# A change to a kernel

A Trainium2 kernel in raw Bass. Each change is traced through the code before it is run; then its result is given, and at the end why.

## The inputs

From the reference program:

~~~python
D_MODEL = 2048
BATCH = 1
SEQ = 256
DEPTH = 1
N_META = 16
CONV_CH = D_MODEL
CONV_WIDTH = 31
GLA_HEADS = 4
GLA_DK = D_MODEL // 2 // GLA_HEADS
GLA_DV = D_MODEL // GLA_HEADS
GLA_GATE_RANK = 16
GLA_TAU = 16.0
GLA_CHUNK = 64
PEER_HEADS = 8
PEER_NKEYS = 128
PEER_N = PEER_NKEYS * PEER_NKEYS
PEER_DK = 256
PEER_TOPK = 16
PEER_TOKEN_BLOCK = 128
EPS = 1e-6
COL_CONV = 2 * CONV_CH
COL_Q = GLA_HEADS * GLA_DK
COL_K = GLA_HEADS * GLA_DK
COL_V = GLA_HEADS * GLA_DV
COL_R = GLA_HEADS * GLA_DV
COL_A = GLA_GATE_RANK
COL_MERGE = 2 * D_MODEL
COL_TOTAL = COL_CONV + COL_Q + COL_K + COL_V + COL_R + COL_A + COL_MERGE
N_MEM = 256
N_MIXERS = 2
EXPAND = 2
INNER = EXPAND * D_MODEL
XA_HEADS = 4
XA_WIDTH = INNER // 4
XA_DIM = XA_WIDTH // XA_HEADS
MIX_WIDTH = INNER - XA_WIDTH
DN_HEAD_DIM = 128
DN_V_HEADS = MIX_WIDTH // DN_HEAD_DIM
DN_QK_HEADS = DN_V_HEADS // 2
DN_QK_WIDTH = DN_QK_HEADS * DN_HEAD_DIM
DN_CONV = 4
DN_CHUNK = 64
SB_HEAD_DIM = 128
SB_BLOCK = 128
def setup_inputs(seed=0):
    out = dict(first_inputs(seed))
    for name, value in second_inputs(seed + 1).items():
        if name != "x":
            out[name + "_2"] = value
    return out
def setup_inputs(seed=0):
    import zlib
    import numpy as np
    out = dict(_drawn_inputs(seed))
    spreads = {}
    factors = {'conv_ln_g': 2.966,
     'conv_ln_b': 3.087,
     'gla_norm_g': 3.449,
     'norm_g_2': 3.802,
     'mem_norm_g_2': 8.0,
     'xa_q_norm_g_2': 8.0,
     'xa_k_norm_g_2': 8.0,
     'dn_out_norm_g_2': 6.136}
    for name, (base, spread) in spreads.items():
        noise = np.random.default_rng([zlib.crc32(name.encode()), seed]).standard_normal(out[name].shape)
        drawn = base * np.exp(spread * noise) if base else spread * noise
        out[name] = __import__('jax').numpy.asarray(drawn.astype(out[name].dtype))
    for name, factor in factors.items():
        out[name] = (out[name] * factor).astype(out[name].dtype)
    return out
~~~

## The kernel

This version passes the check below. Parts that the changes do not touch are left out, as marked.

~~~python
import itertools
import math
from contextlib import ExitStack, contextmanager
import concourse.bass as bass
from concourse import mybir
F32 = mybir.dt.float32
U32 = mybir.dt.uint32
ALU = mybir.AluOpType
ACT = mybir.ActivationFunctionType
AX = mybir.AxisListType
ds = bass.ds
P = 128
D = 2048
KT = D // P
TX = 256
NM = 16
T = NM + TX
MT = TX // P
EPS = 1e-6
PW = 256
RING = 4
# ... lines 22 to 30 left out
C_V = C_K + GH * GDK
C_R = C_V + GH * GDV
C_A = C_R + GH * GDV
C_MERGE = C_A + GRANK
QKT = GH * GDK // P
GC = 128
GTAU = 16.0
# ... lines 38 to 44 stand in the diff
CQKV = 2 * KH * DH + VH * DH
C_AB = CQKV
C_XQ = CQKV + 2 * VH
B_AT = 32
AB = B_AT + VH
XH, XD = 4, 256
C_Z = C_XQ + XH * XD
# ... lines 52 to 64 left out
def build(nc, a, out):
# ... lines 66 to 85 left out
    with outer:
        def tensor(name, shape, dt=F32):
            return outer.enter_context(nc.sbuf_tensor(name, shape, dt))
        PS = outer.enter_context(nc.psum_tensor("PS", [P, BANKS, BANK], F32))
        ring = tensor("ring", [P, RING, KT, PW])
        ident = tensor("ident", [P, P])
        ones = tensor("ones", [P, P])
        iota = tensor("iota", [P, NKEY])
# ... lines 94 to 98 left out
        idx = tensor("idx", [P, MT * PH, PTOP], U32)
# ... lines 100 to 105 left out
        def load_turn(sp, source, i, g0):
            for s in range(RING):
                sp.wait_ge(tile_ready, TPP * (g0 + s + 1) + i * TPI)
                sp.dma_start(ring[:, s, :, :], source(s, i)).then_inc(slot_loaded[s], 16)
        def panels(w, first):
            return lambda s, i: w[first + s + i * RING]
        wout_panel, wq_panel = panels(a["w_out"], 0), panels(a["peer_wq"], 0)
        G_WO, G_WQ, G_DN = 0, 8, 16
        WQ_END = TPI + TPP * G_DN
        def spot(at, *shape):
            return shaped(mem[:, at:at + math.prod(shape)], shape)
        def ring_spot(at, *shape):
            return shaped(ring_f[:, at:at + math.prod(shape)], shape)
        ring_f = ring[:, :, :, :].rearrange("p s k n -> p (s k n)")
# ... lines 120 to 131 left out
        wslot = ring_spot(0, FS, KT, P)
# ... lines 133 to 141 left out
        keyT, grow = spot(31488, 2 * PH, P), spot(33536, D)
# ... lines 143 to 153 left out
        ks_f = [ring_spot(10240 + half * TRI, TRI) for half in range(2)]
        attS, vm = ring_spot(10240 + 2 * TRI, GH, GC), ring_spot(10752 + 2 * TRI, KT, NM)
        caus, stat = ring_spot(11008 + 2 * TRI, GC), ring_spot(11136 + 2 * TRI, 2, TX)
        assert 11136 + 2 * TRI + 2 * TX <= 4 * 4096
# ... lines 158 to 165 left out
        with phase() as c:
# ... lines 167 to 181 left out
            with nc.Block() as block:
                @block.sync
                def _(sp):
# ... lines 185 to 207 left out
                    for s in range(RING):
                        sp.wait_ge(tile_fin, LATE - 3 if s == 0 else NF)
                        sp.dma_start(ring[:, s, :, :], wout_panel(s, 0)).then_inc(slot_loaded[s], 16)
                    sp.wait_ge(tap_in, 32)
                @block.gpsimd
                def _(pool):
# ... lines 214 to 218 left out
                    nc.gpsimd.iota(iota[:, :], [[1, NKEY]], base=0, channel_multiplier=0,
# ... lines 220 to 428 left out
                def _(act):
                    at = [2 * KT]
                    def evict_to(upto):
                        for n in range(at[0], upto):
# ... lines 433 to 436 left out
                            if kind == "k":
                                nc.scalar.activation(kq[:, t, :], src[:, 0:T], ACT.Copy).then_inc(kq_out, 1)
                            elif kind == "q":
                                nc.scalar.activation(kq[:, NT + t, NM:T], src[:, 0:TX], ACT.Copy).then_inc(kq_out, 1)
                            elif kind == "v":
                                nc.scalar.activation(vm[:, t, :], src[:, 0:NM], ACT.Copy).then_inc(v_out, 1)
                                nc.scalar.activation(vT[:, t, :], src[:, NM:T], ACT.Copy).then_inc(v_out, 1)
# ... lines 444 to 459 left out
                    def kt_evict(n, L):
                        act.wait_ge(kt_done, n + 1)
                        nc.scalar.activation(kdt[0:L, :, :], PS[0:L, 0:2, :].rearrange("p b (t n) -> p (b t) n", n=P),
                                             ACT.Copy).then_inc(kt_out, 1)
                    def vt_evict(n, L):
                        act.wait_ge(vt_done, n + 1)
                        nc.scalar.activation(vt[0:L, :, :], PS[0:L, 0:4, :], ACT.Copy).then_inc(vt_out, 1)
# ... lines 467 to 474 left out
                    def o_evict(n):
                        act.wait_ge(o_inv, n + 1)
                        for h in range(GH):
                            nc.scalar.activation(o_tok[:, h, :], PS[:, h, :], ACT.Copy, scale=rsn[:, 1, h:h + 1]).then_inc(o_out, 1)
# ... lines 479 to 488 left out
                    nc.scalar.activation(scale_of[:, NM:T], PS[:, 1, 0:TX], ACT.Copy).then_inc(scale_ready, 1)
# ... lines 490 to 495 left out
                    nc.scalar.activation(alT, PS[0:GRANK, 0, 0:T], ACT.Copy).then_inc(al_out, 1)
# ... lines 497 to 556 left out
                def _(dve):
# ... lines 558 to 735 left out
                    evict_to(82)
                    out_evict(0)
                    evict_to(84)
                    o_inverse(1)
                    evict_to(86)
                    out_evict(1)
# ... lines 742 to 751 stand in the diff
        assert 20736 + US * GU + KU * TX <= 27392
        def xn_t(k):
# ... lines 754 to 768 stand in the diff
        turnk, turnw, dots = spot(33536, MT, 2, P), spot(34048, MT, P), spot(34304, MT, P)
        first, second = spot(34560, OS, NKEY), spot(34560 + OS * NKEY, OS, NKEY)
        assert 31488 + 2 * CU <= 33280 and 34560 + 2 * OS * NKEY <= MEM
        Vg = spot(22272, GS, CG)
        Vd = spot(22272 + GS * CG, VS, CD)
        assert 22272 + GS * CG + VS * CD <= 30464
# ... lines 775 to 778 left out
        kx_dram = nc.dram_tensor("memory_keys", (P, XH * XD // P, TX), F32).ap()
        vx_dram = nc.dram_tensor("memory_values", (P, MT, XH * XD), F32).ap()
        mem_dram = nc.dram_tensor("memory_turned", (P, KT, TX), F32).ap()
        pick_dram = nc.dram_tensor("second_keys", (MT, P, P), F32).ap()
# ... lines 783 to 787 left out
        keys, ex, den, rden, negmax = piece(MT, 2, P), piece(HN, PTOP), piece(HN), piece(HN), piece(HN)
        best = spot(34048, HN, PTOP)
        ssf, rs2, ssp, ssm, pidx = piece(11, MT), piece(2, MT), piece(MT, 8), piece(2, MT), piece(1)
        spare = spot(20736, P)
        assert _o[0] <= 31488
        _o[0] = 27392
        sw2, cand, cand2 = piece(2, NKEY), piece(PTOP * PTOP), piece(PTOP * PTOP)
# ... lines 795 to 800 left out
        assert _o[0] <= 29440
        LOWEST = -3.0e38
        LINKS = 20
        WS = 5
        wts = ring[:, :, :, :].rearrange("p s k n -> p (s k n)")[:, 0:WS * KT * P].rearrange("p (s k n) -> p s k n", k=KT, n=P)
        wt_in = [sem(f"wt_in{s}") for s in range(WS)]
# ... lines 807 to 813 stand in the diff
                return range(0)
            if s < PTOP:
                return range(s * NPG // PTOP, (s + 1) * NPG // PTOP)
# ... lines 817 to 825 stand in the diff
             exp_ready, found, den_ready, u_used, gelu_ready, w_ready, kv_taken, it_done, it_out, hot_chain, hot_act,
             h_spilled, h_back, mem_spilled, mem_back, kvc_done, kv_spilled, u_done, u_out, keys_spilled, oh_made, pk_done, picked,
             hp_done, hp_ready, tw_done, tw_out, pidx_ready,
             hot_dve, hot_pool, oh_used, w_done,
             w_out, vd_used, vg_used, y_dense, y_added, f_squares, f_roots, y_ready, f_chain, f_by_row, nt_done,
             nt_out, pool_step, dve_step, pe_step) = (sem("p_" + n) for n in (
# ... lines 832 to 844 left out
            u_in = [sem(f"u_in{s}") for s in range(US)]
            vg_in = [sem(f"vg_in{s}") for s in range(GS)]
            vd_in = [sem(f"vd_in{s}") for s in range(VS)]
            ut_in = [sem(f"ut_in{s}") for s in range(UT)]
            oh_in = [sem(f"oh_in{s}") for s in range(PG)]
            wkv_in = [sem(f"wkv_in{s}") for s in range(2)]
            with nc.Block() as block:
                @block.sync
                def _(sp):
# ... lines 854 to 858 left out
                    sp.dma_start(mem_dram, memT).then_inc(mem_spilled, 16)
# ... lines 860 to 863 left out
                    for i in range(NKEY):
                        if i == MT:
                            sp.wait_ge(sc_done, PH)
                        if i >= UT:
                            sp.wait_ge(u_done, i - UT + 1)
                        sp.dma_start(Ut[i % UT], a["peer_ud"][i]).then_inc(ut_in[i % UT], 16)
                        if i == 122:
                            sp.wait_ge(found, HN)
                            sp.dma_start(pick_dram.rearrange("m t k -> t m k"), keys[:, :, 1, :]).then_inc(keys_spilled, 16)
                    def second_keys(g):
                        if g >= PG:
                            sp.wait_ge(pk_done, g - PG + 1)
                        sp.dma_start(oh[:, g % PG, :, :],
                                     pick_dram[g // NPG, 4 * (g % NPG):4 * (g % NPG) + 4, :].unsqueeze(0).broadcast_to([P, 4, P])
                                     ).then_inc(oh_in[g % PG], 16)
                    def kv_out(p):
                        sp.wait_ge(kv_taken, 2 * (p + 1))
                        to = kx_dram[:, 2 * p:2 * p + 2, :] if p < NKV // 2 else vx_dram[:, :, (p - NKV // 2) * PW:(p - NKV // 2 + 1) * PW]
                        sp.dma_start(to, kv_stage).then_inc(kv_spilled, 16)
                    sp.wait_ge(keys_spilled, 16)
                    for g in range(PG):
                        second_keys(g)
# ... lines 886 to 902 stand in the diff
                    sp.wait_ge(u_used, HN * PTOP)
                    for i in range(NKEY):
                        if i == VS:
                            sp.dma_start(h_tok, h_dram).then_inc(h_back, 16)
                        if i == 2 * VS:
                            sp.wait_ge(w_out, MT * P // 4)
                            sp.dma_start(kx, kx_dram).then_inc(kx_in, 16)
                        if i >= VS:
                            sp.wait_ge(vd_used, i - VS + 1)
                        sp.dma_start(Vd[:, i % VS, :], a["peer_vd"][i * P:(i + 1) * P, :]).then_inc(vd_in[i % VS], 16)
# ... lines 913 to 916 left out
                    for s in range(WS):
                        sp.wait_ge(vd_used, min(16 * (s + 1), NKEY - VS))
                        sp.wait_ge(vg_used, HN * PTOP - (6 if s == 0 else 2))
                        sp.dma_start(wts[:, s, :, :], a["dn_tiles"][48 + s]).then_inc(wt_in[s], 16)
                    sp.wait_ge(vg_used, HN * PTOP)
                    sp.dma_start(vx, vx_dram).then_inc(vx_in, 16)
                @block.gpsimd
                def _(pool):
                    for n in range(HN):
# ... lines 926 to 928 left out
                        for j in range(PTOP):
                            at = n * PTOP + j
                            if at >= US:
                                pool.wait_ge(u_used, at - US + 1)
                                pool.sem_inc(pool_step, 1)
                            nc.gpsimd.indirect_dma_start(
                                Ug[:, at % US, :], None, a["peer_ug"],
                                bass.IndirectOffsetOnAxis(ap=idx[:, n, j:j + 1], axis=0)).then_inc(u_in[at % US], 16)
                            for g in pick_groups(at):
                                pool.wait_ge(oh_in[g % PG], 16 * (g // PG + 1))
                                pool.wait_ge(pidx_ready, 1)
                                x = oh[:, g % PG, :, :].rearrange("p q k -> p (q k)")
                                nc.gpsimd.tensor_scalar(x, x, pidx, None, ALU.is_equal).then_inc(oh_made, 1)
                    pool.wait_ge(u_used, HN * PTOP)
                    for n in range(HN):
                        for j in range(PTOP):
                            at = n * PTOP + j
                            if at == GS:
                                pool.wait_ge(it_out, 1)
                                for x in range(HOT0 + 3, MT * P, 4):
                                    m, t = divmod(x, P)
                                    pool.wait_ge(oh_used, x - OS + 1)
                                    nc.gpsimd.tensor_scalar(second[:, x % OS, :], iota[:, :], turnk[:, m, 1, t:t + 1], None,
                                                            ALU.is_equal).then_inc(hot_pool, 1)
                            if at >= GS:
                                pool.wait_ge(vg_used, at - GS + 1)
                                pool.sem_inc(pool_step, 1)
                            nc.gpsimd.indirect_dma_start(
                                Vg[:, at % GS, :], None, a["peer_vg"],
                                bass.IndirectOffsetOnAxis(ap=idx[:, n, j:j + 1], axis=0)).then_inc(vg_in[at % GS], 16)
                @block.tensor
                def _(pe):
# ... lines 961 to 978 left out
                    for p in range(2 * RING):
                        s = p % RING
                        pe.wait_ge(slot_loaded[s], 16 * (G_WO // RING + 1 + p // RING))
                        for m in range(MT):
# ... lines 983 to 985 left out
                            for k in range(KT):
                                last = nc.tensor.matmul(PS[:, n % 4, 0:PW], mixT[:, k, m * P:(m + 1) * P], ring[:, s, k, :],
# ... lines 988 to 994 left out
                    def score_products(h):
# ... lines 996 to 1001 left out
                        for m in range(MT):
                            for side in range(2):
                                last = nc.tensor.matmul(PS[:, 4 + h % 2, (2 * m + side) * NKEY:(2 * m + side + 1) * NKEY],
                                                        q2T[:, h % 2, side, m * P:(m + 1) * P], keyT[:, side * PH + h, :],
                                                        start=True, stop=True)
                        last.then_inc(sc_done, 1)
                    for h in range(PH):
                        s = h % RING
                        pe.wait_ge(slot_loaded[s], 16 * (G_WQ // RING + 1 + h // RING))
                        for side in range(2):
# ... lines 1012 to 1016 left out
                            for k in range(KT):
# ... lines 1018 to 1022 left out
                                last = nc.tensor.matmul(PS[:, n % 4, 0:TX], ring[:, s, k, side * P:(side + 1) * P], xn_t(k),
# ... lines 1024 to 1027 left out
                    score_products(PH - 1)
                    for i in range(NKEY):
                        pe.wait_ge(ut_in[i % UT], 16 * (i // UT + 1))
                        if i < BANKS_U:
                            pe.wait_ge(q_out, 2 * PH - 3 + i)
                        else:
                            pe.wait_ge(u_out, MT * (i - 3))
                        for k in range(KU):
                            last = nc.tensor.matmul(PS[:, i % BANKS_U, 0:TX], Ut[i % UT][:, k * P:(k + 1) * P], xnD[:, k, :],
                                                    start=(k == 0), stop=(k == KU - 1))
                        last.then_inc(u_done, 1)
                    pe.wait_ge(found, HN)
                    pe.wait_ge(sc_out, 2 * PH)
# ... lines 1041 to 1043 left out
                                                       ident[:, :])
                    last.then_inc(it_done, 1)
                    def pick_products(g):
                        m, t = divmod(4 * g, P)
                        pe.wait_ge(oh_made, g + 1)
                        if g < PB:
                            pe.wait_ge(u_out, MT * NKEY)
# ... lines 1051 to 1058 stand in the diff
                        if n == 0:
                            pe.wait_ge(mem_back, 16 * (UT + 1))
                            pe.wait_ge(it_out, 1)
                        elif r == 0:
                            pe.wait_ge(kv_taken, 2 * p)
                        pe.wait_ge(wkv_in[n % 2], 16 * (n // 2 + 1))
                        for side in range(2):
                            half = slice(side * P, (side + 1) * P)
                            for kk in range(2):
                                k, w = 2 * r + kk, wkv[:, n % 2, kk, :]
                                x, y = (w[:, half], mem_t(k)) if p < NKV // 2 else (mem_t(k)[:, half], w)
                                last = nc.tensor.matmul(PS[:, KVB[side], 0:PW], x, y, start=(k == 0), stop=(k == KT - 1))
                        last.then_inc(kvc_done, 1)
# ... lines 1072 to 1079 left out
                    def scatter(n):
                        if n % 4 == 0 and n >= 8:
                            pe.wait_ge(w_out, n // 4 - 1)
                        if n < HOT0:
                            pe.wait_ge(hot_act, n + 1)
                        else:
                            pe.wait_ge(hot_dve, n - HOT0 + 1)
                            if n % 4 == 2:
                                pe.wait_ge(hot_act, HOT0 + (n - HOT0) // 4 + 1)
                            elif n % 4 == 3:
                                pe.wait_ge(hot_pool, (n - HOT0) // 4 + 1)
                        nc.tensor.matmul(PS[:, 6 + (n // 4) % 2, (n % 4) * P:(n % 4 + 1) * P], second[:, n % OS, :],
                                         first[:, n % OS, :], start=True, stop=True).then_inc(oh_used, 1)
                    def dense(i, m):
                        pe.wait_ge(vd_in[i % VS], 16 * (i // VS + 1))
                        if i == 0:
                            pe.wait_ge(w_out, NKEY // 4 * (m + 1))
                            pe.wait_ge(kv_taken, 2 * NKV)
# ... lines 1098 to 1121 stand in the diff
                            weight_transpose(1)
                        scatter(n)
                        if n >= P and n % 32 == 31:
                            dense((n - P) // 32, 0)
                    for i in range(NKEY - VS):
                        if i >= VS:
                            dense(i, 0)
                        dense(i, 1).then_inc(vd_used, 1)
                    for m in range(MT):
                        for i in range(NKEY - VS, NKEY):
# ... lines 1132 to 1143 left out
                def _(act):
                    def h_evict(p):
                        act.wait_ge(ht_done, p + 1)
                        for k in range(2):
                            nc.scalar.activation(xn_t(2 * p + k), PS[:, 4 + p % 2, k * TX:(k + 1) * TX], ACT.Copy,
# ... lines 1149 to 1154 left out
                    def mem_evict(n):
                        act.wait_ge(mt_done, n + 1)
                        for k in range(2):
                            nc.scalar.activation(memT[:, 2 * n + k, :], PS[:, 6 + n % 2, k * TX:(k + 1) * TX], ACT.Copy,
                                                 scale=pcol("mem_norm_g_2", 2 * n + k)).then_inc(mt_out, 1)
                    for p in range(2 * RING):
# ... lines 1161 to 1167 left out
                        if p == 2:
                            act.wait_ge(m_scale, 1)
                            for m in range(MT):
                                nc.scalar.activation(mem_tok[:, m, :], mem_tok[:, m, :], ACT.Copy,
# ... lines 1172 to 1183 left out
                    def score_evict(h):
# ... lines 1185 to 1187 left out
                        for m in range(MT):
                            if h == 0 and m:
                                act.wait_ge(xn_done, MT)
                            nc.scalar.activation(score_t(m * PH + h), PS[:, 4 + h % 2, m * 2 * NKEY:(m + 1) * 2 * NKEY], ACT.Copy,
                                                 scale=rs2[:, 0, m:m + 1]).then_inc(sc_out, 1)
                    def gates(n):
                        act.wait_ge(max_ready, n + 1)
                        nc.scalar.activation(ex[:, n, :], best[:, n, :], ACT.Exp, bias=negmax[:, n:n + 1],
                                             accum_out=den[:, n:n + 1]).then_inc(exp_ready, 1)
                    def gelu(m):
                        act.wait_ge(hp_ready, m + 1)
                        nc.scalar.activation(dots[:, m, :], dots[:, m, :], ACT.Gelu).then_inc(gelu_ready, 1)
# ... lines 1200 to 1207 stand in the diff
                    links = [0]
                    def chained(ins):
                        links[0] += 1
                        ins.then_inc(hot_chain, 1)
                        act.wait_ge(hot_chain, links[0])
                    def hot(x, side, n):
                        m, t = divmod(n, P)
                        chained(nc.scalar.activation(x, iota[:, :], ACT.Abs, bias=turnk[:, m, side, t:t + 1], scale=-1.0))
                        return nc.scalar.activation(x, x, ACT.Relu, bias=1.0, scale=-1.0)
                    def hots(t):
                        if t >= OS:
                            act.wait_ge(oh_used, t - OS + 1)
                        x = first[:, t % OS, :]
                        chained(hot(x, 0, t))
                        nc.scalar.activation(x, x, ACT.Copy, scale=turnw[:, 0, t:t + 1])
                        hot(second[:, t % OS, :], 1, t).then_inc(hot_act, 1)
                    for h in range(PH):
                        for side in range(2):
# ... lines 1226 to 1228 left out
                            nc.scalar.activation(q2T[:, h % 2, side, :], PS[:, (2 * h + side) % 4, 0:TX], ACT.Copy).then_inc(q_out, 1)
                            if h and side == 0:
                                score_evict(h - 1)
                    score_evict(PH - 1)
                    def kv_evict(p):
                        act.wait_ge(kvc_done, KT // 2 * (p + 1))
                        if p:
                            act.wait_ge(kv_spilled, 16 * p)
                        for side in range(2):
# ... lines 1238 to 1256 stand in the diff
                    weights_turned(0)
                    act.wait_ge(tw_out, 1)
                    for t in range(HOT0):
# ... lines 1260 to 1266 stand in the diff
                    for p in range(panel, NKV):
                        kv_evict(p)
                    gelu(1)
                    for x in range(HOT0 + 2, MT * P, 4):
                        act.wait_ge(oh_used, x - OS + 1)
                        hot(second[:, x % OS, :], 1, x).then_inc(hot_act, 1)
                        if x > HOT0 + 2:
                            w_evict(x // 4 - 1)
                        if x == TURN1 - 2:
# ... lines 1276 to 1286 left out
                    for m in range(MT):
                        act.wait_ge(vg_used, PH * PTOP * (m + 1))
# ... lines 1289 to 1300 left out
                    for k in range(1, KT, 4):
                        act.wait_ge(nt_done, k // 2 + 1)
                        for j in (k - 1, k):
                            nc.scalar.activation(hT[:, j, :], turned_rows(j), ACT.Copy, scale=pcol("norm_g_2", j)).then_inc(nt_out, 1)
                @block.vector
                def _(dve):
# ... lines 1307 to 1323 left out
                    for m in range(MT):
                        hc = h_tok[:, m, CU:D]
                        nc.vector.scalar_tensor_tensor(hc, hc, rs2[:, 0, m:m + 1], grow[:, CU:D], ALU.mult, ALU.mult).then_inc(xn_done, 1)
# ... lines 1327 to 1329 left out
                    def search(n):
                        m, h = divmod(n, PH)
# ... lines 1332 to 1384 left out
                        nc.vector.scalar_tensor_tensor(idx[:, n, :], picked[:, 0, :], float(NKEY), picked[:, 1, :],
                                                       ALU.mult, ALU.add).then_inc(found, 1)
                        assert at[0] == LINKS * (n + 1), at
                    def softmax_gates():
                        dve.wait_ge(exp_ready, HN)
                        nc.vector.reciprocal(rden, den).then_inc(den_ready, 1)
                        dve.wait_ge(den_ready, 1)
                        nc.vector.tensor_tensor(ex, ex, rden.unsqueeze(2).broadcast_to([P, HN, PTOP]), ALU.mult).then_inc(den_ready, 1)
                    def pick_sums(g):
                        m, t = divmod(4 * g, P)
                        dve.wait_ge(pk_done, g + 1)
                        for q in range(4):
                            x = PS[:, g % PB, q * P:(q + 1) * P]
                            nc.vector.scalar_tensor_tensor(x, iota[:, :], turnk[:, m, 0, t + q:t + q + 1], x, ALU.is_equal, ALU.mult,
                                                           accum_out=hp[:, m, t + q:t + q + 1]).then_inc(picked, 1)
                    def whole_dots(m):
                        dve.wait_ge(hp_done, m + 1)
                        dve.wait_ge(u_used, PH * PTOP * (m + 1))
                        nc.vector.scalar_tensor_tensor(dots[:, m, :], PS[:, 4, 2 * m * P:(2 * m + 1) * P], rs2[:, 0, m:m + 1],
                                                       dots[:, m, :], ALU.mult, ALU.add).then_inc(hp_ready, 1)
                    def weights(m):
                        dve.wait_ge(den_ready, 2)
                        dve.wait_ge(gelu_ready, m + 1)
                        nc.vector.tensor_tensor(dots[:, m, :], dots[:, m, :],
                                                ex[:, PH * m:PH * (m + 1), :].rearrange("p h j -> p (h j)"), ALU.mult).then_inc(w_ready, 1)
                    def one_hots(n):
                        m, t = divmod(n, P)
                        if n % 4 == 0:
                            dve.wait_ge(oh_used, n + 1 - OS + 1)
                            nc.vector.tensor_tensor(second[:, 0:2, :], iota[:, :].unsqueeze(1).broadcast_to([P, 2, NKEY]),
                                                    turnk[:, m, 1, t:t + 2].unsqueeze(2).broadcast_to([P, 2, NKEY]),
                                                    ALU.is_equal)
                        elif n % 4 > 1:
                            dve.wait_ge(oh_used, n - OS + 1)
                        nc.vector.tensor_scalar(first[:, n % OS, :], iota[:, :], turnk[:, m, 0, t:t + 1], turnw[:, m, t:t + 1],
# ... lines 1420 to 1423 left out
                    for n in range(HN):
                        runs = beside.get(n, ())
                        steps = itertools.chain.from_iterable(search(later) for later in runs)
                        for j in range(PTOP):
                            at = n * PTOP + j
                            m, h = divmod(n, PH)
                            dve.wait_ge(u_in[at % US], 16 * (at // US + 1))
                            nc.vector.tensor_tensor_reduce(out=Ug[:, at % US, :], in0=Ug[:, at % US, :],
                                                           in1=h_tok[:, m, CU:D], scale=1.0, scalar=0.0, op0=ALU.mult, op1=ALU.add,
                                                           accum_out=dots[:, m, h * PTOP + j:h * PTOP + j + 1]).then_inc(u_used, 1)
# ... lines 1434 to 1445 stand in the diff
                            pass
                    whole_dots(1)
                    dve.wait_ge(tw_out, 1)
                    for n in range(HOT0, MT * P):
                        if n == TURN1:
                            weights(1)
# ... lines 1452 to 1483 left out
                    for n in range(HN):
                        m, h = divmod(n, PH)
                        for j in range(PTOP):
                            at = n * PTOP + j
                            hc = h_tok[:, m, CD:D]
                            if n == HN - 3 and j == 0:
# ... lines 1490 to 1492 left out
                            if n == HN - 1 and j == PTOP - 3:
                                add_dense(0)
                                gained(0, by_dense)
                            if n == HN - 1 and j == PTOP - 2:
                                biases(0)
                            if n == HN - 1 and j == PTOP - 1:
                                row_scales(0)
                            dve.wait_ge(vg_in[at % GS], 16 * (at // GS + 1))
                            if at:
                                dve.wait_ge(vg_used, at)
                            nc.vector.scalar_tensor_tensor(hc, Vg[:, at % GS, :], dots[:, m, h * PTOP + j:h * PTOP + j + 1], hc,
                                                           ALU.mult, ALU.add).then_inc(vg_used, 1)
                    dve.wait_ge(vg_used, HN * PTOP)
# ... lines 1506 to 1548 left out
        assert [wt for _, wt, _ in tiles[0:WS]] == [48 + s for s in range(WS)]
        assert all(tiles[n][0] == tiles[n + 1][0] for n in range(0, NTILE, 2))
        before = [{kind: sum(1 for x in tiles[:n] if x[0] == kind) for kind in "xcz"} for n in range(NTILE + 1)]
# ... lines 1552 to 1571 left out
        assert upto[-1] == NTILE * KT
# ... lines 1573 to 1621 left out
        with phase() as c:
            (hin, ab_done, ab_out, tile_done, conv_chain, silu_done, z_silu, gated, xq_taken,
             squares, summed, roots, inverse, normed, bchain, gchain, dchain2, mchain, ttr, tout, s_done, mx, e_done, rcp,
             p_ready, pt_done, pt_out, xo_done, xo_out, copied, decay_out, kqk_done, d_ready, dec_ready,
             qx_ready, n_ready, no_ready, p_done, p_out, y_done, y_out, tr_done, vt_out, u_done, u_out, st_done, s1_out,
             r_ready, ks_done, o_done, o_out, kd_ready, fixed, o_squares, o_summed, o_roots, o_inverse, o_normed,
             o2_taken, stored) = (sem("s2_" + n) for n in (
# ... lines 1629 to 1633 left out
                "p_out", "inv_done", "inv_out", "vk_transposed", "vk_out", "u_done", "u_out", "s1_done", "s1_out",
# ... lines 1635 to 1637 left out
            with nc.Block() as block:
                @block.sync
                def _(sp):
# ... lines 1641 to 1646 left out
                    for i in range(4):
                        for s in range(RING):
# ... lines 1649 to 1659 left out
                            sp.dma_start(ring[:, s, :, :], a["out2_panels"][i * RING + s]).then_inc(slot_loaded[s], 16)
# ... lines 1661 to 1703 left out
                def _(pe):
                    at = [0, 0]
                    def fill(name):
                        assert plan[at[0]][0] == name, (plan[at[0]], name)
                        at[0] += 1
                        while at[1] < upto[at[0] - 1]:
                            n, k = divmod(at[1], KT)
# ... lines 1711 to 1796 left out
                    for i in range(NG):
# ... lines 1798 to 1811 left out
                        for l in range(LEV):
                            for m in range(MT):
# ... lines 1814 to 1818 left out
                                for h in range(VG):
                                    to = PS[:, m, h * P:(h + 1) * P]
                                    if l == 0:
                                        last = nc.tensor.transpose(to, No[:, m, h, :], ident[:, :])
                                    else:
                                        last = nc.tensor.matmul(to, No[:, m, h, :], Y[:, m, h, :], start=True, stop=True)
# ... lines 1825 to 1880 left out
                        pe.wait_ge(u_out, i * 2 + 2)
# ... lines 1882 to 1894 left out
                    for i in range(4):
                        for cg in range(2):
                            for f in range(2):
                                s = 2 * cg + f
                                pe.wait_ge(slot_loaded[s], 16 * (G_DN // RING + i + 1))
                                for m in range(MT):
# ... lines 1901 to 1903 left out
                                    for j, k in enumerate(ks[f]):
                                        if i == 0 and cg == 0 and f == 1 and m == 0 and k == late[0]:
                                            pe.wait_ge(gated, before[NTILE]["z"])
                                        last = nc.tensor.matmul(PS[:, t, 0:PW], A2[:, 24 + f * KT + k, m * P:(m + 1) * P],
                                                                ring[:, s, k, :], start=(f == 0 and j == 0),
# ... lines 1909 to 1911 left out
                def _(act):
# ... lines 1913 to 1919 left out
                    def drain(name):
                        for n in range(at[0], finished_before(name)):
                            kind, _, dst = tiles[n]
                            had = before[n][kind]
                            if kind == "x":
                                act.wait_ge(tile_done, n // 2 * 2 + 2)
                                nc.scalar.activation(A2[:, dst, :], bank_of(n), ACT.Copy).then_inc(xq_taken, 1)
# ... lines 1927 to 1963 left out
                    nc.scalar.activation(abT, PS[0:AB, 4, 0:TX], ACT.Copy).then_inc(ab_out, 1)
# ... lines 1965 to 1979 left out
                    for n in range(2):
                        nc.scalar.activation(col[:, n, :, :], PS[:, 5 - n, 0:MT * VH].rearrange("p (m h) -> p m h", m=MT),
                                             ACT.Copy).then_inc(tout, 1)
# ... lines 1983 to 1990 left out
                    for h in range(XH):
# ... lines 1992 to 1998 left out
                        nc.scalar.activation(pT[:, MT * h:MT * (h + 1), :], PS[:, 5, :].rearrange("p (j n) -> p j n", n=TX),
                                             ACT.Copy).then_inc(pt_out, 1)
                        drain(f"t{h}")
                        act.wait_ge(xo_done, h + 1)
                        nc.scalar.activation(A2[:, 48 + 2 * h:50 + 2 * h, :], PS[:, 4, :].rearrange("p (d n) -> p d n", n=TX),
                                             ACT.Copy).then_inc(xo_out, 1)
                        drain(f"o{h}")
                        if h == 1:
                            assert at[0] >= 16, at
# ... lines 2008 to 2012 left out
                    assert at[0] >= 24, at
# ... lines 2014 to 2018 left out
                    assert at[0] >= 32, at
# ... lines 2020 to 2027 left out
                    for i in range(NG):
# ... lines 2029 to 2036 left out
                        nc.scalar.activation(kq[:, 0:QG, :], A2[:, 4 * i + QG:4 * i + 2 * QG, :], ACT.Copy).then_inc(copied, 1)
                        nc.scalar.activation(kq[:, QG:2 * QG, :], A2[:, 4 * i:4 * i + QG, :], ACT.Copy).then_inc(copied, 1)
                        act.wait_ge(silu_done, 24 + VG * (i + 1))
                        nc.scalar.activation(vg[:, :, :], A2[:, 24 + VG * i:24 + VG * (i + 1), :], ACT.Copy).then_inc(copied, 1)
# ... lines 2041 to 2051 left out
                        for l in range(LEV):
                            for m in range(MT):
                                act.wait_ge(p_done, i * (LEV * MT) + (l * MT + m + 1))
                                nc.scalar.activation(Pb[:, m, :, :], q4(m), ACT.Copy).then_inc(p_out, 1)
# ... lines 2056 to 2058 left out
                        nc.scalar.activation(kt, PS[:, 2, 0:QG * P].rearrange("p (h n) -> p h n", n=P), ACT.Copy).then_inc(vt_out, 1)
                        act.wait_ge(y_out, i * (LEV * MT) + LEV * MT)
                        nc.scalar.activation(vt[:, 0, :, :], q4(0), ACT.Copy).then_inc(vt_out, 1)
                        act.wait_ge(tr_done, i * 2 + 2)
                        nc.scalar.activation(vt[:, 1, :, :], q4(1), ACT.Copy).then_inc(vt_out, 1)
                        drain(f"g{i}c0")
                        act.wait_ge(st_done, i + 1)
                        nc.scalar.activation(S1, q4(5), ACT.Copy).then_inc(s1_out, 1)
                        drain(f"g{i}c2")
                        for m in range(MT):
# ... lines 2069 to 2071 left out
                            nc.scalar.activation(A2[:, 24 + VG * i:24 + VG * (i + 1), m * P:(m + 1) * P], q4(m), ACT.Copy).then_inc(o_out, 1)
# ... lines 2073 to 2082 left out
                def _(dve):
                    at = [0]
                    def evict(n):
                        kind, wt, dst = tiles[n]
                        had = before[n][kind]
                        if kind == "c":
                            src, to = bank_of(n), dacc[:, had % 4, :]
# ... lines 2090 to 2092 left out
                            for d in range(DCONV):
                                j = PD - d
                                tap = dcw[:, j * (CQKV // P) + wt:j * (CQKV // P) + wt + 1]
                                if d == 0:
                                    ins = nc.vector.tensor_scalar(to, src, tap, None, ALU.mult)
                                else:
                                    dve.wait_ge(conv_chain, DCONV * had + d)
                                    ins = nc.vector.scalar_tensor_tensor(to[:, d:], src[:, 0:TX - d], tap, to[:, d:],
# ... lines 2101 to 2168 left out
                    for i in range(NG):
# ... lines 2170 to 2227 left out
                        nc.vector.tensor_tensor(u[:, 0, :, :], q4(4), cast4(colg(1, 0, i)), ALU.mult).then_inc(u_out, 1)
                        dve.wait_ge(u_out, i * 2 + 1)
# ... lines 2230 to 2238 left out
                        nc.vector.tensor_tensor(u[:, 1, :, :], q4(2), cast4(colg(1, 1, i)), ALU.mult).then_inc(u_out, 1)
# ... lines 2240 to 2250 left out
_NAMES = ['x', 'meta_tokens', 'norm1_g', 'w_in', 'w_alpha2', 'b_alpha', 'conv_w', 'conv_b', 'conv_ln_g',
          'conv_ln_b', 'w_conv_out', 'gla_norm_g', 'w_gla_out', 'w_out', 'norm2_g', 'peer_wq', 'peer_k1',
# ... lines 2253 to 2278 left out
    for at, w in ((C_MERGE, w_co), (C_MERGE + D, w_go)):
# ... lines 2280 to 2284 left out
    for name, (t, at, rows) in PAR.items():
# ... lines 2286 to 2307 left out
~~~

## The check

Each version is built for the chip and then run in the instruction-level simulator with its race detector on. The run must end, and the outputs must be finite and agree with the reference within bounds. A version can fail by a data race, a semaphore race, a deadlock, NaN or inf, wrong values, a read of memory that it has not written, or a refusal by the build. The simulator fills memory that was never written with NaN and refuses most reads of bytes that still belong to an earlier tile.

## Change 1, to the kernel above

~~~diff
--- before.py
+++ after.py
@@ -38,7 +38,7 @@
 GSUB = 16
 PH, NKEY, PTOP = 8, 128, 16
 CD = 1280
-CU = 768
+CU = 896
 DH = 128
 VH = 24
 KH = 12
@@ -742,10 +742,9 @@
                     evict_to(NF)
         def flat(t):
             return t.rearrange("p k n -> p (k n)")
-        HN, US, GS, VS, OS = MT * PH, 4, 4, 4, 4
+        HN, US, GS, VS, OS, LO = MT * PH, 4, 4, 4, 4, 16
         CG, GU, KU, UT, BANKS_U, PG, PB = D - CD, D - CU, CU // P, 4, 4, 4, 3
-        W0 = ring[:, :, :, :].rearrange("p s k n -> p (s k n)").rearrange("p (i t) -> p i t", t=P)
-        W1 = spot(4096, NKEY, P)
+        W0, W1 = ring_spot(0, NKEY // LO, P, LO), spot(4096, NKEY // LO, P, LO)
         weights_of = (W0, W1)
         Ug = spot(20736, US, GU)
         xnD, xnR = spot(20736 + US * GU, KU, TX), spot(8192 + KU * TX, KT - KU, TX)
@@ -754,15 +753,16 @@
             return xnD[:, k, :] if k < KU else xnR[:, k - KU, :]
         sq_tok, memT = spot(20736, MT, D), spot(4096, KT, TX)
         def score_t(n):
-            at = 4096 + 104 * P + n * 2 * NKEY if n < PH else 34560 + (n - PH) * 2 * NKEY if n < PH + 4 else \
-                4096 + 120 * P + (n - PH - 4) * 2 * NKEY
+            at = 4096 + 96 * P + n * 2 * NKEY if n < PH else 34560 + (n - PH) * 2 * NKEY if n < PH + 4 else \
+                4096 + 112 * P + (n - PH - 4) * 2 * NKEY
             return spot(at, 2 * NKEY)
         oh = spot(27392, PG, 4, P)
         q2T = spot(29440, 2, 2, TX)
         Ut = [h_tok[:, s, 0:CU] if s < MT else spot(31488 + (s - MT) * CU, CU) for s in range(UT)]
         NKV, KVB, MPS = 8, (3, 5), KU // 2
         wkv, kv_stage = spot(29440, 2, 2, PW), xnD[:, KU - 2:KU, :]
-        assert UT * MPS + KU - 2 >= KT
+        KD = KT - UT * MPS
+        assert KD <= KU - 2
         def mem_t(k):
             return Ut[k // MPS][:, (k % MPS) * TX:(k % MPS + 1) * TX] if k < UT * MPS else xnD[:, k - UT * MPS, :]
         hp = spot(33280, MT, P)
@@ -807,7 +807,7 @@
         ab_in = sem("wab_in")
         wab = spot(4096 + 3200, KT, AB)
         beside = {n: (2 * n + 2, 2 * n + 3) for n in range(HN // 2 - 1)}
-        NPG, FIRST_PICK, SPREAD = P // 4, 10, 64
+        NPG, FIRST_PICK, SPREAD = P // 4, 13, 28
         def pick_groups(at):
             s = at - FIRST_PICK * PTOP
             if s < 0:
@@ -817,9 +817,11 @@
             s -= PTOP
             return range(NPG + min(s * NPG // SPREAD, NPG), NPG + min((s + 1) * NPG // SPREAD, NPG))
         assert [g for at in range(HN * PTOP) for g in pick_groups(at)] == list(range(MT * NPG))
-        HOT0, TURN1, AHEAD = 112, 116, 2
+        HOT0, TURN1, AHEAD = 80, 84, 2
         def second_groups(s):
-            return AHEAD + (NPG - AHEAD) * 4 * s // HOT0
+            return AHEAD + (NPG - AHEAD) * 2 * s // HOT0
+        def chunks_with(g):
+            return (g + 1) // 2 if g < NPG else NPG // 2 + 3 * (g - NPG + 1) // 2
         with phase() as c:
             (f_in, h_added, h_squares, ht_done, ht_out, m_squares, m_roots,
              m_scale, m_scaled, mt_done, mt_out, h_sum, h_roots, h_scale, xn_done, q_out, sc_done, sc_out, chain, max_ready,
@@ -886,17 +888,19 @@
                     sp.wait_ge(mem_spilled, 16)
                     sp.wait_ge(u_done, NKEY)
                     for s in range(UT):
-                        sp.dma_start(Ut[s], mem_dram[:, s * MPS:(s + 1) * MPS, :].rearrange("p k n -> p (k n)")).then_inc(mem_back, 16)
-                    sp.dma_start(xnD[:, 0:KU - 2, :], mem_dram[:, UT * MPS:KT, :]).then_inc(mem_back, 16)
-                    for n in range(NKV * KT // 2):
-                        if PG <= n + 2 < MT * NPG:
-                            second_keys(n + 2)
-                        if n >= 2:
-                            sp.wait_ge(kvc_done, n - 1)
-                        p, r = divmod(n, KT // 2)
-                        sp.dma_start(wkv[:, n % 2, :, :], a["mem_w_kv_2"][p, :, 2 * r:2 * r + 2, :]).then_inc(wkv_in[n % 2], 16)
-                        if p and r == 2:
-                            kv_out(p - 1)
+                        sp.dma_start(Ut[s][:, 0:MPS * TX], mem_dram[:, s * MPS:(s + 1) * MPS, :].rearrange("p k n -> p (k n)")
+                                     ).then_inc(mem_back, 16)
+                    sp.dma_start(xnD[:, 0:KD, :], mem_dram[:, UT * MPS:KT, :]).then_inc(mem_back, 16)
+                    for g in range(MT * NPG):
+                        if PG <= g + 2 < MT * NPG:
+                            second_keys(g + 2)
+                        for n in range(chunks_with(g - 1), chunks_with(g)):
+                            if n >= 2:
+                                sp.wait_ge(kvc_done, n - 1)
+                            p, r = divmod(n, KT // 2)
+                            sp.dma_start(wkv[:, n % 2, :, :], a["mem_w_kv_2"][p, :, 2 * r:2 * r + 2, :]).then_inc(wkv_in[n % 2], 16)
+                            if p and r == 2:
+                                kv_out(p - 1)
                     kv_out(NKV - 1)
                     sp.wait_ge(kv_spilled, 16 * NKV)
                     sp.wait_ge(pk_done, MT * NPG)
@@ -1051,8 +1055,8 @@
                         else:
                             pe.wait_ge(picked, 4 * (g - PB + 1))
                         for q in range(4):
-                            last = nc.tensor.matmul(PS[:, g % PB, q * P:(q + 1) * P], oh[:, g % PG, q, :],
-                                                    weights_of[m][:, :, t + q], start=True, stop=True)
+                            last = nc.tensor.matmul(PS[:, g % PB, q * P:(q + 1) * P].rearrange("p (b l) -> p b l", l=LO), oh[:, g % PG, q, :],
+                                                    weights_of[m][:, :, t + q, :], start=True, stop=True)
                         last.then_inc(pk_done, 1)
                     def memory_products(n):
                         p, r = divmod(n, KT // 2)
@@ -1098,24 +1102,25 @@
                         for at in range(0, CD, BANK):
                             w = min(BANK, CD - at)
                             to = PS[:, 2 * m + at // BANK, :] if w == BANK else PS[:, 4 + m, 0:w]
-                            last = nc.tensor.matmul(to, weights_of[m][:, i, :], Vd[:, i % VS, at:at + w],
+                            last = nc.tensor.matmul(to, weights_of[m][:, i // LO, :, i % LO], Vd[:, i % VS, at:at + w],
                                                     start=(i == 0), stop=(i == NKEY - 1))
                         return last
-                    assert NKV * KT // 2 == MT * NPG
+                    def turn(g):
+                        pick_products(g)
+                        for n in range(chunks_with(g - 1), chunks_with(g)):
+                            memory_products(n)
+                    assert NKV * KT // 2 == chunks_with(MT * NPG - 1)
                     for g in range(NPG):
-                        pick_products(g)
-                        memory_products(g)
+                        turn(g)
                     picked_transpose(0)
                     for g in range(NPG, NPG + AHEAD):
-                        pick_products(g)
-                        memory_products(g)
+                        turn(g)
                     weight_transpose(0)
                     for n in range(HOT0):
                         scatter(n)
-                        if n % 4 == 3:
-                            for g in range(NPG + second_groups(n // 4), NPG + second_groups(n // 4 + 1)):
-                                pick_products(g)
-                                memory_products(g)
+                        if n % 2:
+                            for g in range(NPG + second_groups(n // 2), NPG + second_groups(n // 2 + 1)):
+                                turn(g)
                     picked_transpose(1)
                     for n in range(HOT0, MT * P):
                         if n == TURN1:
@@ -1200,8 +1205,8 @@
                     def w_evict(g):
                         m, t = divmod(4 * g, P)
                         act.wait_ge(oh_used, 4 * g + 4)
-                        nc.scalar.activation(weights_of[m][:, :, t:t + 4].rearrange("p i t -> p t i"),
-                                             PS[:, 6 + g % 2, :].rearrange("p (t i) -> p t i", i=NKEY), ACT.Copy).then_inc(w_out, 1)
+                        nc.scalar.activation(weights_of[m][:, :, t:t + 4, :],
+                                             PS[:, 6 + g % 2, :].rearrange("p (t b l) -> p b t l", t=4, l=LO), ACT.Copy).then_inc(w_out, 1)
                     def weights_turned(m):
                         act.wait_ge(tw_done, m + 1)
                         nc.scalar.activation(turnw[:, m, :], PS[:, 4, (2 * m + 1) * P:(2 * m + 2) * P], ACT.Copy).then_inc(tw_out, 1)
@@ -1238,19 +1243,20 @@
                             nc.scalar.activation(kv_stage[:, side, :], PS[:, KVB[side], 0:PW], ACT.Copy).then_inc(kv_taken, 1)
                     act.wait_ge(mem_spilled, 16)
                     for i in range(NKEY):
-                        if i == 104:
+                        if i == 96:
                             act.wait_ge(found, PH)
-                        if i == 120:
+                        if i == 112:
                             act.wait_ge(found, HN)
                         act.wait_ge(u_done, i + 1)
                         for m in range(MT):
-                            nc.scalar.activation(weights_of[m][:, i, :], PS[:, i % BANKS_U, m * P:(m + 1) * P], ACT.Copy).then_inc(u_out, 1)
-                        if i >= 32 and (i - 32) % 6 == 0:
-                            gates((i - 32) // 6)
+                            nc.scalar.activation(weights_of[m][:, i // LO, :, i % LO], PS[:, i % BANKS_U, m * P:(m + 1) * P], ACT.Copy).then_inc(u_out, 1)
+                        if 20 <= i < 20 + 6 * HN and (i - 20) % 6 == 0:
+                            gates((i - 20) // 6)
                     act.wait_ge(it_done, 1)
                     nc.scalar.activation(turnk, PS[:, 5, :].rearrange("p (m a n) -> p m a n", m=MT, n=P), ACT.Copy).then_inc(it_out, 1)
                     act.wait_ge(it_out, 1)
-                    panel = NKV // 2
+                    panel = chunks_with(NPG - 1) * 2 // KT
+                    assert chunks_with(NPG + AHEAD - 1) < KT // 2 * (panel + 1)
                     for p in range(panel):
                         kv_evict(p)
                     gelu(0)
@@ -1260,7 +1266,7 @@
                         hots(t)
                         if t % 4 == 3 and t > 3:
                             w_evict(t // 4 - 1)
-                            if panel < NKV and second_groups(t // 4) >= KT // 2 * (panel - NKV // 2 + 1):
+                            if panel < NKV and chunks_with(NPG + second_groups(t // 2 - 1) - 1) >= KT // 2 * (panel + 1):
                                 kv_evict(panel)
                                 panel += 1
                     w_evict(HOT0 // 4 - 1)
@@ -1434,12 +1440,12 @@
                             if n == FIRST_PICK and j == 0:
                                 softmax_gates()
                                 dve.wait_ge(it_out, 1)
+                            if n == FIRST_PICK + 1 and j == 0:
+                                whole_dots(0)
+                            if n == FIRST_PICK + 1 and j == 1:
+                                weights(0)
                             for g in pick_groups(at):
                                 pick_sums(g)
-                            if n == FIRST_PICK + 1 and j == 1:
-                                whole_dots(0)
-                            if n == FIRST_PICK + 1 and j == 3:
-                                weights(0)
                             for _ in range(len(runs) + (j % 4 == 3)):
                                 next(steps, None)
                         for _ in steps:
~~~

### Trace

1. The hunks, in order.
   - CU goes from 768 to 896.
   - LO=16 is added. W0 and W1 become `[P, 8, 128, 16]` views. GU=1152, KU=7, and xnD and xnR move.
   - score_t moves to 96*P and 112*P. MPS=3, KD=4.
   - FIRST_PICK=13, SPREAD=28, HOT0=80, TURN1=84. second_groups steps in twos and chunks_with is new.
   - SP: the memT reload is sliced, and the wkv loads are paced by chunks_with.
   - PE: pick_products and dense use the new views, `turn(g)` is new, and scatter interleaves turns after every odd n.
   - ACT: w_evict, the u_out copies, the found waits, the gates timing, the initial panel count and the kv_evict condition.
   - DVE: whole_dots(0) and weights(0) move ahead of pick_sums.

2. Space. Ug is 20736 + 4*1152 = 25344. xnD is 7*256 = 1792, ending at 27136, within the asserted 27392. xnR is 9984..12288, clear of memT (4096..8192). Ut slots 2 and 3 end at 31488 + 1792 = 33280, exactly where hp begins, and the assert allows equality. sq_tok ends at 24832, below xnD. Vg is 22272..25344 and now meets xnD without overlap.

3. Do the scores still sit only under weights written after their search? Block b of W1 starts at 4096 + 2048*b. Scores 0..7 occupy 16384..18432, which is block 6 (i=96..111). `if i == 96: act.wait_ge(found, PH)` covers them. Scores 12..15 begin at 18432, block 7, covered by `i == 112` with `found, HN`. The gates run at i=20..110, sixteen of them. These places agree.

4. Memory reload. `Ut[s][:, 0:MPS * TX]` is 768 of 896 columns, four slots hold 12 tiles, and xnD[:, 0:4] holds the other 4. kv_stage is xnD[:, 5:7], which is disjoint. mem_t indexes the same places.

5. New operands. pick_products writes `(b l)`, so column b*16+l = i, the old order. w_evict reads `(t b l)` as `p b t l`, matching the destination dims 8, 4, 16. dense takes a stationary operand with element step 16, with partitions still from dim 0. The late wts loads into the ring cover 2048 columns each, which is block s (i=16s..16s+15). `sp.wait_ge(vd_used, min(16 * (s + 1), NKEY - VS))` is therefore still the right bound.

6. Pick schedule. s=at-208 gives two groups per trip for 16 trips. Then s=0..27 spreads 32 groups over at=224..251, so the list assert holds. whole_dots(0) at n=14, j=0 needs hp_done 1. PE supplies it after groups 0..31, all of whose sums were issued by at=223. weights(0) at at=225 needs gelu(0), and ACT reaches that after kv_evict(0) and kv_evict(1).

7. First panels. chunks_with(31)=16, so panel = 16*2//16 = 2. kv_evict(1) needs kv_spilled 16, and SP issues kv_out(0) at chunk 10. Turns 32 and 33 bring the count to 16 + 3*2//2 = 19 < 24, so the new assert holds. chunk 16 waits for kv_taken 4, which kv_evict(0) and kv_evict(1) give. The start does not block.

8. The scatter loop couples PE and ACT, so can PE wait for a kv_evict that ACT reaches only after a later scatter?
   - PE, after odd n, runs turns up to group 32 + second_groups(n//2 + 1).
   - A first chunk of panel p waits `pe.wait_ge(kv_taken, 2 * p)`.
   - ACT evicts only when t%4==3, on `chunks_with(NPG + second_groups(t // 2 - 1) - 1) >= KT // 2 * (panel + 1)`.
   - hots(t) first needs `act.wait_ge(oh_used, t - OS + 1)`, that is t-3.
   - With s = n//2+1, ACT at t=4k+3 tests s=2k only. PE reaches odd s as well, after n=4k+1.

9. Counts: second_groups(s) = 2 + 60s//80, and chunks C = 16 + 3*second_groups(s)//2.
   - s=4: 5, 23. s=5: 5, 23. s=6: 6, 25. The 24 boundary is crossed at even s (n=11). ACT at t=15 tests s=6 and needs only oh_used 12, which scatter(11) gives, so kv_evict(2) runs.
   - s=12: 11, 32. s=13: 32. s=14: 34. ACT at t=27 tests s=12 and evicts panel 3.
   - s=19: 16, 40. s=20: 17, 41. Chunk 40 first appears after n=39. ACT at t=43 needs oh_used 40, which is met, so panel 4 is evicted. panel is now 5 and kv_taken will be 10.

10. Next boundary, 48.
    - s=26: 60*26//80 = 19, so 21 groups, and C = 16 + 63//2 = 47.
    - s=27: 1620//80 = 20, so 22 groups, and C = 16 + 66//2 = 49.
    - s=27 is reached after n=53, where n//2 = 26. There PE runs turn(53), whose chunks are range(47, 49).
    - memory_products(47) completes panel 5. memory_products(48) has p=6, r=0 and waits for kv_taken >= 12.
    - Only kv_evict increments kv_taken, two per panel, and panels 0..4 give 10. PE needs kv_evict(5).

11. Does ACT reach kv_evict(5)?
    - At t=55 it tests second_groups(27-1)=21, chunks_with(52)=47, and 47 >= 48 is false.
    - The next test is t=59 (s=28, 23 groups, C=50), which would evict.
    - PE has issued scatters 0..53, so oh_used stops at 54. hots(56) needs 53 and hots(57) needs 54, and both pass.
    - hots(58) needs 58-4+1 = 55, the increment of scatter(54).
    - scatter(54) stands behind memory_products(48) in PE's program. ACT never gets to t=59, and PE never gets past the wait.

12. Could another engine release either wait? oh_used is incremented only by scatter's matmul. SP may load chunk 48 into wkv once kvc_done reaches 47, but that does not touch kv_taken. The DVE one-hots start at n=80. The trailing `for p in range(panel, NKV): kv_evict(p)` comes after the ACT loop. Nothing closes the cycle, and no engine speed changes it, because both sides wait on fixed counts.

13. Remaining places. TURN1-2=82 equals HOT0+2, so ACT's test meets it. Pool's range starts at 83 and PE's hot_pool count matches. chunks_with(63) = 64, which satisfies its assert. Lines around the wab load and the host packing are left out, so they cannot be judged.

14. Weighing: layouts, spaces and reuse waits agree wherever printed. The one fault is certain on every schedule: PE in turn(53) waits for kv_taken 12 while ACT in hots(58) waits for oh_used 55. The forecast is a deadlock midway through the scatter loop, before any output is complete.

Verdict before the run: it deadlocks (chance of passing: 4 in 100).

### Result

The version deadlocked.

~~~text
DeadlockException: Deadlock detected!
simulate(): machine quiescent with 28 timeline(s) still parked — deadlock:
  core 0 I-11449: parked on SemWait { wait: SyncWait { sync_type: semaphore, id: 143, ant_name: Some("p_kv_taken"), wait_mode: sem_ge_imm, wait_value: Some(12), wait_reg: None }, receive_overhead_ns: 12 }
  core 0 I-14354: parked on SemWait { wait: SyncWait { sync_type: semaphore, id: 167, ant_name: Some("p_onehot_used"), wait_mode: sem_ge_imm, wait_value: Some(55), wait_reg: None }, receive_overhead_ns: 8 }
  core 0 I-16589: parked on SemWait { wait: SyncWait { sync_type: semaphore, id: 158, ant_name: Some("p_picks_done"), wait_mode: sem_ge_imm, wait_value: Some(55), wait_reg: None }, receive_overhead_ns: 7 }
[cut]
~~~

## Trying a fix

Steps 8 to 12 found it: the p_kv_taken wait for 12 is PE's at chunk 48, and the p_onehot_used wait for 55 is ACT's in hots(58). The p_picks_done wait for 55 is DVE's pick_sums(54), behind turn(53). ACT must test odd s too; the message is cut.

~~~diff
--- before.py
+++ after.py
@@ -1267,7 +1267,7 @@
                         if t % 4 == 3 and t > 3:
                             w_evict(t // 4 - 1)
-                            if panel < NKV and chunks_with(NPG + second_groups(t // 2 - 1) - 1) >= KT // 2 * (panel + 1):
-                                kv_evict(panel)
-                                panel += 1
+                        if t % 2 and panel < NKV and chunks_with(NPG + second_groups(t // 2 - 1) - 1) >= KT // 2 * (panel + 1):
+                            kv_evict(panel)
+                            panel += 1
                     w_evict(HOT0 // 4 - 1)
                     for p in range(panel, NKV):
~~~

At odd t ACT tests the turns issued after scatter(t - 4), which hots(t) has already awaited. Panels 2 to 6 leave at t = 15, 27, 41, 57 and 71, and panel 7 in the trailing loop. At t = 57 the kv_evict(5) comes before the wait for 55. The w_evict order stays. The remaining risk is a race or an error in left-out lines that the deadlock hid, since no output was reached. Chance of passing: 85 in 100.

The patched version passed the check.

The pass confirms the cause: with the test at odd `t`, the scatter loop ends and the outputs agree; the patched version was not run on a chip. The patch cures the fault and leaves PE's waits as they were. It gives up no part of the change; panels 4 to 6 are evicted at `t` = 41, 57 and 71, on counts recomputed for the patched lines. No other printed place needs mending.

## Why change 1 failed

The rule is the code's own: each queue waits on a fixed count that only the other raises, so the release must come before its engine waits for a count that the stalled queue has yet to raise. Before the change PE issued turns only after `n % 4 == 3` and ACT tested at the same step, so each boundary had its test. A chip would likely hang too (not run); the Trainium skill's page on debugging hangs lists unsatisfiable semaphore waits as a cause.

The trace in hindsight. The forecast was right. Step 8 asked the deciding question, and steps 10 and 11 answered it; both hold on a recount. Step 9's earlier boundaries also recount, for the failing version. The pass of the patched version settles for the simulator the layout and space checks of steps 2 to 5. Step 6 leans on left-out lines for where `hp_done` is raised.

To carry over. When a change makes one engine advance in finer steps, recompute at each boundary whether the engine that must release it reaches that release before it waits for a count that the first engine raises only after the stalled wait. Waits on counts already raised do not block.
